# A change to a kernel

A Trainium2 kernel in Tile. Each change is traced through the code before it is run; then its result is given, and at the end why.

## The inputs

From the reference program:

~~~python
D_MODEL = 1024
BATCH = 1
SEQ = 256
DEPTH = 2
HEAD_DIM = 64
BLOCK = 128
WINDOW = 128
A_Q_HEADS = 8
A_KV_HEADS = 2
A_GROUP = A_Q_HEADS // A_KV_HEADS
B_HEADS = 4
B_V_DIM = 2 * HEAD_DIM
D_FF = 2816
RMS_EPS = 1e-6
NEG_INF = -1e30
A_Q_COLS = A_Q_HEADS * HEAD_DIM
A_KV_COLS = A_KV_HEADS * HEAD_DIM
B_QK_COLS = B_HEADS * 2 * HEAD_DIM
B_V_COLS = B_HEADS * B_V_DIM
IN_COLS = A_Q_COLS + 2 * A_KV_COLS + 2 * B_QK_COLS + B_V_COLS
MIX_WIDTH = A_Q_COLS + B_V_COLS
SPLITS = list(np.cumsum([A_Q_COLS, A_KV_COLS, A_KV_COLS, B_QK_COLS, B_QK_COLS]))
kernel_name = "hybrid_swa_sink_diffattn_alibi_macaron"
_drawn_inputs = setup_inputs
def setup_inputs(seed: int = 0) -> dict:
    key = jax.random.key(seed)
    ks = jax.random.split(key, 24)
    f32 = jnp.float32
    def nrm(k, shape, scale):
        return jax.random.normal(k, shape, f32) * scale
    def gain(k, shape):
        return 1.0 + 0.02 * jax.random.normal(k, shape, f32)
    return {
        "x": jax.random.normal(ks[0], (BATCH, SEQ, D_MODEL), f32),
        "ffn1_norm": gain(ks[1], (DEPTH, D_MODEL)),
        "ffn1_w_gate": nrm(ks[2], (DEPTH, D_MODEL, D_FF), D_MODEL ** -0.5),
        "ffn1_w_up": nrm(ks[3], (DEPTH, D_MODEL, D_FF), D_MODEL ** -0.5),
        "ffn1_w_down": nrm(ks[4], (DEPTH, D_FF, D_MODEL), D_FF ** -0.5),
        "mix_norm": gain(ks[5], (DEPTH, D_MODEL)),
        "w_in": nrm(ks[6], (DEPTH, D_MODEL, IN_COLS), D_MODEL ** -0.5),
        "sink": nrm(ks[7], (DEPTH, A_Q_HEADS), 0.5),
        "lam_q1": nrm(ks[8], (DEPTH, HEAD_DIM), 0.1),
        "lam_k1": nrm(ks[9], (DEPTH, HEAD_DIM), 0.1),
        "lam_q2": nrm(ks[10], (DEPTH, HEAD_DIM), 0.1),
        "lam_k2": nrm(ks[11], (DEPTH, HEAD_DIM), 0.1),
        "diff_subln": gain(ks[12], (DEPTH, B_V_DIM)),
        "w_out": nrm(ks[13], (DEPTH, MIX_WIDTH, D_MODEL), MIX_WIDTH ** -0.5),
        "ffn2_norm": gain(ks[14], (DEPTH, D_MODEL)),
        "ffn2_w_gate": nrm(ks[15], (DEPTH, D_MODEL, D_FF), D_MODEL ** -0.5),
        "ffn2_w_up": nrm(ks[16], (DEPTH, D_MODEL, D_FF), D_MODEL ** -0.5),
        "ffn2_w_down": nrm(ks[17], (DEPTH, D_FF, D_MODEL), D_FF ** -0.5),
        "final_norm": gain(ks[18], (D_MODEL,)),
    }
def setup_inputs(seed=0):
    import zlib
    import numpy as np
    out = dict(_drawn_inputs(seed))
    spreads = {}
    factors = {'ffn1_norm': 4.012,
     'sink': 47.0,
     'lam_q1': 2.725,
     'diff_subln': 18.475,
     'ffn2_norm': 5.64,
     'final_norm': 8.422,
     'lam_k2': 4.095}
    for name, (base, spread) in spreads.items():
        noise = np.random.default_rng([zlib.crc32(name.encode()), seed]).standard_normal(out[name].shape)
        drawn = base * np.exp(spread * noise) if base else spread * noise
        out[name] = __import__('jax').numpy.asarray(drawn.astype(out[name].dtype))
    for name, factor in factors.items():
        out[name] = (out[name] * factor).astype(out[name].dtype)
    return out
~~~

## The kernel

This version passes the check below. Parts that the changes do not touch are left out, as marked.

~~~python
import math
from contextlib import ExitStack
import concourse.bass as bass
import concourse.tile as tile
from concourse import mybir
from concourse.masks import make_identity
from concourse._compat import with_exitstack
F32 = mybir.dt.float32
F32R = mybir.dt.float32r
AF = mybir.ActivationFunctionType
ALU = mybir.AluOpType
P = 128
D = 1024
S = 256
DEPTH = 2
FF = 2816
KC = D // P
FC = FF // P
NGRP = FF // 512
HB = 4
EPS = 1e-6
QA, KA, VA, QB, KB, VB = 0, 512, 640, 768, 1280, 1792
BIG = 1e33
# ... lines 24 to 35 stand in the diff
    tp = ctx.enter_context(tc.tile_pool(name="tp", bufs=1))
    ps = ctx.enter_context(tc.tile_pool(name="ps", bufs=1, space=bass.MemoryType.PSUM))
    uid = [0]
    def nm_(s):
        uid[0] += 1
        return f"{s}_{uid[0]}"
    def bank():
        return ps.tile([P, 512], F32, tag="ps", bufs=8, name=nm_("ps"))
    def halves(b):
        return b.rearrange("p (a n) -> p a n", a=2)
    def blk(dt=F32R):
        return s4.tile([P, 2, 512], dt, tag="s4", name=nm_("s4"))
# ... lines 48 to 57 stand in the diff
        def __init__(self, kn, n, moves, key=None, prep=None, src=None, free=None, behind=None):
            self.kn, self.n, self.moves, self.prep = kn, n, moves, prep
            self.behind = behind
            self.key = object() if key is None else key
            self.src = self.key if src is None else src
            self.free = [self.src] if free is None else free
    specs = []
    raws = {}
# ... lines 66 to 68 left out
    def rows(w, c0, n, k0=0, kn=None):
        kn = (w.shape[0] // P if kn is None else kn)
        return w[k0 * P:(k0 + kn) * P, c0:c0 + n].rearrange("(k p) n -> p k n", p=P)
    def plain(w, c0, n, k0=0, kn=None, **how):
# ... lines 73 to 75 left out
    def seven(wg, wu, c0, downs):
# ... lines 77 to 80 left out
        def gather(k, to):
            def add():
                pool.dma_start(raws[to], w[k], accum_op=ALU.add)
            return add
        def plus(x, to):
            def prep():
                for h in (0, 2):
                    x_, t_ = [raws[i][:, h:h + 2] for i in (x, to)]
                    dve.tensor_tensor(t_, t_, x_, op=ALU.add)
            return prep
        def both(*fs):
            def prep():
                for f_ in fs:
                    f_()
# ... lines 95 to 105 left out
    def emit_dma(i):
        s = specs[i]
        raws[s.key] = raw = wp.tile([P, s.kn, s.n], F32, tag="raw", bufs=N_RAW, name=nm_("raw"))
        for dst, src in s.moves(raw):
            if i > 1:
                sp.dma_start(dst, src)
            else:
                for k in range(s.kn):
                    sp.dma_start(dst[:, k:k + 1], src[:, k:k + 1])
                    yield
        if s.behind is not None:
            s.behind()
    def emit_split(i):
        s = specs[i]
        kn, n, raw = s.kn, s.n, raws[s.src]
        hi = wp.tile([P, kn, n], F32R, tag="whi", bufs=N_HI, name=nm_("whi"))
        lo = wp.tile([P, kn, n], F32R, tag="wlo", bufs=N_LO, name=nm_("wlo"))
        loaded[i] = (hi, lo)
        cuts = [0, kn // 2, kn] if i > 1 and (i not in fine or kn < 4) else [kn * j // 4 for j in range(5)]
        for a, b in zip(cuts, cuts[1:]):
            if n == D:
                views = [(t[0][:, a:b, c:c + 512], t[1][:, a:b, c:c + 512], t[2][:, a:b, c:c + 512])
                         for t in [(raw, hi, lo)] for c in (0, 512)]
            elif i not in paired:
                views = [(raw[:, a:b], hi[:, a:b], lo[:, a:b])]
            else:
                views = [(raw.rearrange("p k (s c d) -> p c k s d", s=2, c=2)[:, c, a:b],
                          hi.rearrange("p k (c s d) -> p c k s d", s=2, c=2)[:, c, a:b],
                          lo.rearrange("p k (c s d) -> p c k s d", s=2, c=2)[:, c, a:b]) for c in range(2)]
            for r_, h_, l_ in views:
                act.copy(h_, r_)
                dve.tensor_tensor(l_, r_, f(h_), op=ALU.subtract)
            if i < 2:
                yield
        for k in s.free:
            raws.pop(k)
    def emit_early(i):
# ... lines 143 to 169 stand in the diff
            down = lambda g, h: plain(wd[l], h * 512, 512, 4 * g, 4)
            for k0 in (0, 4):
                specs.extend(plain(w[l], 0, 512, k0, 4) for w in (wg, wu))
            for g in range(1, NGRP):
                downs = [down(g - 1, h) for h in range(2)]
                if g in SEVEN:
                    specs.extend(seven(wg[l], wu[l], g * 512, downs))
                else:
                    specs.extend(plain(w[l], g * 512, 512, k0, 4) for w in (wg, wu) for k0 in (0, 4))
                    specs.extend(downs)
            for k0 in (0, 4):
                def gu_moves(t, k0=k0, ws=(wg[l], wu[l])):
                    return [(t[:, :, h * 256:h * 256 + 256], rows(w, FF - 256, 256, k0, 4)) for h, w in enumerate(ws)]
                specs.append(Step(4, 512, gu_moves))
# ... lines 184 to 189 left out
        for c0 in (KB, KB + 256, QB, QB + 256):
            specs.append(plain(wi, c0, 256))
        specs.append(plain(wi, KA, 256))
        for c in range(2):
            def qa_moves(t, c=c, wi=wi):
                return [(t[:, :, h * P:(h + 1) * P], rows(wi, QA + h * 256 + c * P, P)) for h in range(2)]
            paired.add(len(specs))
            specs.append(Step(KC, 256, qa_moves))
        for k0 in (0, 4):
            specs.append(plain(wi, VB, 512, k0, 4))
        wo = w_out[l]
        for k0 in (4, 6):
            specs.append(plain(wo, 0, D, k0, 2))
        for k0 in (0, 2):
            def o_moves(t, k0=k0, wo=wo):
                return [(t[g * 64:g * 64 + 64], wo[g * 256 + k0 * 64:g * 256 + (k0 + 2) * 64].rearrange("(k p) n -> p k n", p=64))
                        for g in range(2)]
            specs.append(Step(2, D, o_moves))
        fine.update(range(mixed + 2, len(specs)))
# ... lines 209 to 215 stand in the diff
        def squares(self, t, c, n):
# ... lines 217 to 244 stand in the diff
            def make(x, y, op):
                v = tmp().rearrange("p a (c s) -> p (a c) s", c=2)
                dve.tensor_tensor(v, x, y, op=op)
                sm = blk().rearrange("p a (c s) -> p (a c) s", c=2)
                act.copy(sm[:, :, 0:P], v)
                dve.tensor_tensor(sm[:, :, P:S], v, f(sm[:, :, 0:P]), op=ALU.subtract)
                self.sm.append(sm)
                return v
            s1 = make(b1, t1, ALU.subtract)
            s2 = make(s1, t0, ALU.add)
            make(t1, t0, ALU.subtract)
            make(b0, s2, ALU.subtract)
        def quarter(self, t, b):
            def of(k):
                xv = self.xs[2 * b + k // 2][:, k % 2]
                return xv[:, t * P:(t + 1) * P], xv[:, S + t * P:S + (t + 1) * P]
            return of
        def summed(self, i):
            return lambda k: (self.sm[i][:, k, 0:P], self.sm[i][:, k, P:S])
        def stats(self, n=512):
            ms = tmp("ms", 2, (P, 2))
            dve.tensor_reduce(ms, self.ss.rearrange("p t (h q) -> p t h q", q=n // 256)[:, :, :, 0],
                              axis=mybir.AxisListType.X, op=ALU.add)
            dve.tensor_scalar(ms, ms, 1.0 / D, EPS, op0=ALU.mult, op1=ALU.add)
            self.r = tmp("r", 2, (P, 2))
            pool.tensor_tensor(self.r, ms, mhalf[:, 0:2], op=ALU.pow)
            self.hr = tmp("hr", 2, (P, 2))
            dve.tensor_scalar_mul(self.hr, self.r, 0.5)
        def spread(self, sl):
# ... lines 274 to 287 stand in the diff
        for e in early:
            next(e)
    ones = const.tile([P, P], F32, name="ones")
    pool.memset(ones, 1.0)
    mhalf = const.tile([P, 8], F32, name="mhalf")
    pool.memset(mhalf, -0.5)
    gcol = const.tile([P, NG], F32, name="gcol")
    gsl = bank()
    pe.transpose(gsl[:, 0:16], grow1, ident[:16, :16])
# ... lines 297 to 312 stand in the diff
    qscA = const.tile([P, 4], F32, name="qscA")
    qscB = const.tile([P, 4], F32, name="qscB")
# ... lines 315 to 362 stand in the diff
        act.activation(lex, lsum, AF.Exp)
        dve.tensor_tensor(nlam, lex[:, 1], lex[:, 0], op=ALU.subtract)
        for l in range(DEPTH):
            dve.tensor_scalar_add(nlam[:, l:l + 1], nlam[:, l:l + 1], -lam_init[l])
            dve.tensor_scalar_mul(gsub[:, l:l + 1], gcol[:, 48 + l:49 + l], 1.0 - lam_init[l])
    def tokens(accs, xs, w, k0, ks=range(4), first=0, last=KC - 1, order=None):
        hi, lo = w
        for k, t in (order or [(k, t) for k in ks for t in range(2)]):
# ... lines 371 to 379 stand in the diff
    def bc(r, n=2):
        return r.unsqueeze(1).to_broadcast([P, n, S])
    KALL = [(k, k) for k in range(KC)]
    def narrow(acc, w, j, xs, kcs, first, last):
        hi, lo = w
        for i, (wk, xk) in enumerate(kcs):
# ... lines 386 to 399 stand in the diff
        norm.spread(bank())
        return sls
    def ngroup(norm, w):
        sl = halves(bank())
        for j in range(2):
            narrow(sl[:, j], w, j, norm.xs, KALL, True, True)
        return sl
# ... lines 407 to 460 stand in the diff
            u2 = put(flat(), p6, m1, ALU.subtract)
            u3 = put(flat(), p7, u2, ALU.add)
# ... lines 463 to 471 stand in the diff
            up(h, u3, g1, 1)
            p3 = prod(norm.summed(3))
            put(u2, u2, p3, ALU.add)
# ... lines 475 to 495 stand in the diff
        def down(hT, g, h, w):
            tokens(accs[h], [None] * (2 * g) + hT, w, 4 * g, last=(FC - 1, G4 - 1) if final and h else FC - 1)
        gs, us = [bank(), bank()], [bank(), bank()]
        if before is None:
            before = norm.late
# ... lines 501 to 536 stand in the diff
    def ffn_end(parts, last):
        accs, hT, rest = parts
        hT = [None] * (2 * (NGRP - 1)) + hT
        hE = []
        w = {0: weights()}
        def group(h, order, a=None, c=slice(None), first=0):
            tokens(a or accs[h], hT, [t[:, :, c] for t in w[h]], G4, first=first, last=last[h], order=order)
        def tail(h, order=BY_TOKENS, a=None, c=slice(None)):
            tokens(a or accs[h], [None] * (2 * NGRP) + hE, [t[:, h, :, c] for t in w["rest"]], 4 * NGRP, last=last[h], order=order)
        group(0, [(k, t) for k in range(3) for t in range(2)])
# ... lines 547 to 553 stand in the diff
        res = Residual(nxt, parts[0])
        group(1, [(0, t) for t in range(2)])
        tail(0)
# ... lines 557 to 564 stand in the diff
        nxt.late = res.late
    def mix(l, norm, nxt_norm):
        kbs = {}
        den_b = tmp("den_b", 1, (P, HB, 4))
        den_a = tmp("den_a", 1, (P, 4, 4))
        def k_finish(t, n, names):
            kt = blk()
            split(kt[:, :n], t[:, :n])
            for i in range(n):
                kbs[names[i]] = kt[:, i]
        def rmul(sl):
            t = tmp()
            dve.tensor_tensor(t, sl, bc(norm.R), op=ALU.mult)
# ... lines 578 to 586 left out
        def scores(q, kb, dist, slopes, init, den):
            sl = [bank(), bank()]
# ... lines 589 to 607 left out
        def soft_b(h, q):
            den = den_b[:, h]
            e, _ = scores(q, kbs["b", h], distB, [slopeB[h]] * 2, [3e38] * 4, den)
            d2 = den.rearrange("p (t a) -> p a t", a=2)
            r = tmp("rc", 4, (P, 2))
            dve.reciprocal(r, d2[:, 1])
            dve.scalar_tensor_tensor(r, in0=r, scalar=nlam[:, l:l + 1], in1=d2[:, 0], op0=ALU.mult, op1=ALU.mult)
            for t in range(2):
                dve.scalar_tensor_tensor(e[:, t, 0:256], in0=e[:, t, 256:512], scalar=r[:, t:t + 1],
                                         in1=e[:, t, 0:256], op0=ALU.mult, op1=ALU.add)
            return e
        def soft_a(c, q):
            ns = nsnk[:, l, c].rearrange("p t s -> p (t s)")
            den = den_a[:, c]
            e, negm = scores(q, kbs["a"], distA, [slopeA[c], slopeA[c + 4]], [ns[:, n:n + 1] for n in range(4)], den)
            es = tmp("es", 4, (P, 4))
            dve.tensor_tensor(es, negm, snk[:, l, c].rearrange("p t s -> p (t s)"), op=ALU.add)
            act.activation(es, es, AF.Exp)
# ... lines 626 to 631 stand in the diff
        q1 = q_finish(ngroup(norm, weights()), [qscB[:, 2:3], qscB[:, 3:4]])
        a_b = [soft_b(0, q0[0]), soft_b(1, q0[1])]
        tkv = rmul(ngroup(norm, weights()))
        k_finish(tkv, 1, ["a"])
        a_b += [soft_b(2, q1[0]), soft_b(3, q1[1])]
        qA0 = q_finish(ngroup(norm, weights()), [qscA[:, 0:1], qscA[:, 1:2]])
        vsl = halves(bank())
        vA = tmp("vA", 1, (P, 2, P))
        for kc in range(2):
            pe.transpose(vsl[:, kc, 0:P], tkv[:, 1, kc * P:(kc + 1) * P], ident)
        act.copy(vA, vsl[:, :, 0:P])
        qA1 = q_finish(ngroup(norm, weights()), [qscA[:, 2:3], qscA[:, 3:4]])
        p_a = [soft_a(0, qA0[0]), soft_a(1, qA0[1])]
        def keys_first(pick):
            out_ = blk(F32)
            for kc in range(2):
                tsl = bank()
# ... lines 649 to 659 left out
        for k0 in (0, 4):
            hi, lo = weights()
            for k in range(4):
                kk = k0 + k
                xv = norm.xs[kk // 2][:, kk % 2]
                for t in range(2):
                    xh, xl = xv[:, t * P:(t + 1) * P], xv[:, S + t * P:S + (t + 1) * P]
# ... lines 667 to 669 left out
            if k0 == 0:
                p_a += [soft_a(2, qA1[0]), soft_a(3, qA1[1])]
                aT.append(keys_first_b(1))
                pT = [keys_first_a(0)]
        act.activation(vB[:, 0], vsl[0], AF.Copy, scale=norm.r[:, 0:1])
        dve.tensor_scalar_mul(vB[:, 1], vsl[1], norm.r[:, 1:2])
        for c in range(1, 4):
            pT.append(keys_first_a(c))
        oT = [blk() for _ in range(4)]
        osl = [bank() for _ in range(2)]
        for t in range(2):
            for h in range(HB):
                for kc in range(2):
                    c0 = (h % 2) * 256 + t * P
                    pe.matmul(osl[t][:, h * P:(h + 1) * P], lhsT=aT[h // 2][:, kc, c0:c0 + P],
                              rhs=vB[:, kc, h * P:(h + 1) * P], start=kc == 0, stop=kc == 1)
        def turned(o):
# ... lines 687 to 693 stand in the diff
            ss = tmp("ss", 1, (P, 2, HB))
            for t in range(2):
                sq = tmp().rearrange("p a n -> p (a n)")
                act.activation(sq, osl[t], AF.Square)
                dve.tensor_reduce(ss[:, t], sq.rearrange("p (h d) -> p h d", h=HB), axis=mybir.AxisListType.X, op=ALU.add)
            d1 = den_b.rearrange("p h (t a) -> p a t h", a=2)[:, 0]
            dd = tmp("dd", 1, (P, 2, HB))
            dve.scalar_tensor_tensor(dd, in0=d1, scalar=EPS, in1=d1, op0=ALU.mult, op1=ALU.mult)
            dve.scalar_tensor_tensor(ss, in0=ss, scalar=1.0 / P, in1=dd, op0=ALU.mult, op1=ALU.add)
            rb = tmp("rb", 1, (P, 2, HB))
            pool.tensor_tensor(rb.rearrange("p t h -> p (t h)"), ss.rearrange("p t h -> p (t h)"), mhalf, op=ALU.pow)
            on = blk(F32)
            for t in range(2):
                dve.tensor_tensor(on[:, t].rearrange("p (h d) -> p h d", h=HB), osl[t].rearrange("p (h d) -> p h d", h=HB),
                                  rb[:, t].unsqueeze(2).to_broadcast([P, HB, P]), op=ALU.mult)
            for hp, src in enumerate(turned(on)):
                dst = oT[2 + hp]
                act.activation(dst[:, :, 0:S], src, AF.Copy, scale=gsub[:, l:l + 1])
                dve.scalar_tensor_tensor(dst[:, :, S:512], in0=src, scalar=gsub[:, l:l + 1], in1=f(dst[:, :, 0:S]),
                                         op0=ALU.mult, op1=ALU.subtract)
        oa = [bank() for _ in range(2)]
        for t in range(2):
            for c in range(4):
                if (t, c) == (1, 2):
                    norm_b()
# ... lines 719 to 725 stand in the diff
        oan = blk(F32)
        for t in range(2):
            dve.tensor_tensor(oan[:, t].rearrange("p (c a d) -> p c a d", c=4, a=2),
                              oa[t].rearrange("p (c a d) -> p c a d", c=4, a=2),
                              ra[:, :, 2 * t:2 * t + 2].unsqueeze(3).to_broadcast([P, 4, 2, 64]), op=ALU.mult)
        accs = [[bank(), bank()] for _ in range(2)]
# ... lines 732 to 753 stand in the diff
    fss = const.tile([P, 2, 4], F32, name="fss")
    gf = []
    def final_gain():
        gf.append(blk(F32))
        sp.dma_start(gf[0].rearrange("p a n -> p (a n)"), nf.partition_broadcast(P))
        pool.memset(fss, 0.0)
    for l in range(DEPTH):
        final = l == DEPTH - 1
# ... lines 762 to 769 stand in the diff
        if not final:
            norm = Norm((l + 1) * 8)
            ffn_close(parts, norm)
    def close(t, c0, n, acc):
        xv = xk[:, t, c0:c0 + n]
        dve.tensor_tensor(xv, acc, xv, op=ALU.add)
        jk = tmp().rearrange("p a n -> p (a n)")
        act.activation(jk[:, :n], xv, AF.Square, accum_out=fss[:, t, c0 // 256:c0 // 256 + 1])
        if c0 == 0:
            pool.tensor_tensor(xv, xv, gf[0][:, 0], op=ALU.mult)
    def finish(t):
        rf = tmp("rf", 2, (P, 1))
        dve.tensor_reduce(rf, fss[:, t], axis=mybir.AxisListType.X, op=ALU.add)
        dve.tensor_scalar(rf, rf, 1.0 / D, EPS, op0=ALU.mult, op1=ALU.add)
# ... lines 784 to 789 left out
    accs = parts[0]
    group, tail = ffn_end(parts, ((FC - 1), FC - 1))
    dve.tensor_tensor(xk[:, 1, 512:D], xk[:, 1, 512:D], accs[1][1], op=ALU.add)
    group(1, [(k, 0) for k in range(2)])
# ... lines 794 to 796 left out
    group(1, [(k, 0) for k in (2, 3)])
# ... lines 798 to 800 left out
    for c in (0, 256):
        acc = bank()[:, 0:256]
        cols = slice(c, c + 256)
        group(1, [(k, 1) for k in range(4)], [None, acc], cols, G4)
# ... lines 805 to 811 left out
def kernel(**inputs):
# ... lines 813 to 819 left out
    for name in _INS:
        a = _np.ascontiguousarray(inputs[name])
        arrays[f"in_{name}_dram"] = a
        args.append(nc.dram_tensor(f"in_{name}_dram", a.shape, _mybir.dt.from_np(a.dtype), kind="ExternalInput").ap())
    for i, (shape, dtype) in enumerate(_OUTS):
        dt = _mybir.dt.from_np(_np.dtype(dtype))
        args.append(nc.dram_tensor(f"out_{i}_dram", shape, dt, kind="ExternalOutput").ap())
# ... lines 827 to 831 left out
~~~

## The check

Each version is built for the chip and then run in the instruction-level simulator with its race detector on. The run must end, and the outputs must be finite and agree with the reference within bounds. A version can fail by a data race, a semaphore race, a deadlock, NaN or inf, wrong values, a read of memory that it has not written, or a refusal by the build. The simulator fills memory that was never written with NaN and refuses most reads of bytes that still belong to an earlier tile. Tile gives a tile its slot at its first write; tiles of one tag take their slots in the order in which the code first writes them, while other ready work may be reordered; a deadlock over slots is found when the kernel is built.

## Change 1, to the kernel above

~~~diff
--- before.py
+++ after.py
@@ -24,12 +24,25 @@
 LOOK, AHEAD = 2, 8
 N_RAW, N_HI, N_LO = 6, 3, 3
 N_S4 = 16
-SEVEN = (1, 3, 4)
+SEVEN = ()
 @with_exitstack
 def trunk(ctx: ExitStack, tc: tile.TileContext, x, n1, g1, u1, d1, nm, w_in, sink,
           lq1, lk1, lq2, lk2, subln, w_out, n2, g2, u2, d2, nf, out):
     nc = tc.nc
-    pe, act, dve, pool, sp = nc.tensor, nc.scalar, nc.vector, nc.gpsimd, nc.sync
+    pool, sp = nc.gpsimd, nc.sync
+    class Kept:
+        def __init__(self, eng):
+            self.eng = eng
+        def __getattr__(self, name):
+            issue = getattr(self.eng, name)
+            def call(*a, **k):
+                ins = issue(*a, **k)
+                if kept[0]:
+                    tc.keep_in_program_order(ins)
+                return ins
+            return call
+    kept = [True]
+    pe, act, dve = Kept(nc.tensor), Kept(nc.scalar), Kept(nc.vector)
     const = ctx.enter_context(tc.tile_pool(name="const", bufs=1))
     wp = ctx.enter_context(tc.tile_pool(name="wp", bufs=1))
     s4 = ctx.enter_context(tc.tile_pool(name="s4", bufs=N_S4))
@@ -48,10 +61,6 @@
     def tmp(tag="tmp", bufs=5, shape=(P, 2, 256), dt=F32):
         return tp.tile(list(shape), dt, tag=tag, bufs=bufs, name=nm_(tag))
     f = lambda t: t.bitcast(F32)
-    def mm(*a, **k):
-        tc.keep_in_program_order(pe.matmul(*a, **k))
-    def flip(*a):
-        tc.keep_in_program_order(pe.transpose(*a))
     def urgent():
         return tc.high_priority(300)
     class Step:
@@ -143,27 +152,30 @@
         yield from emit_dma(i)
         yield from emit_split(i)
     at = dict(use=0, dma=2, prep=2, split=2)
-    def weights():
+    def ahead(n):
+        n = min(n, len(specs) - 1)
+        while True:
+            if at["split"] <= n and at["prep"] > at["split"]:
+                for _ in emit_split(at["split"]):
+                    pass
+                at["split"] += 1
+            elif at["prep"] <= min(n + 1, len(specs) - 1) and at["dma"] > at["prep"] and \
+                    (specs[at["prep"]].prep is None or at["split"] >= at["prep"]):
+                if specs[at["prep"]].prep is not None:
+                    specs[at["prep"]].prep()
+                at["prep"] += 1
+            elif at["dma"] < min(at["use"] + AHEAD, len(specs)) and (specs[at["dma"]].moves is None or len(raws) < N_RAW):
+                if specs[at["dma"]].moves is not None:
+                    for _ in emit_dma(at["dma"]):
+                        pass
+                at["dma"] += 1
+            else:
+                break
+    def weights(look=LOOK):
         i = at["use"]
         at["use"] += 1
         if i > 1:
-            while True:
-                if at["split"] <= min(i + LOOK, len(specs) - 1) and at["prep"] > at["split"]:
-                    for _ in emit_split(at["split"]):
-                        pass
-                    at["split"] += 1
-                elif at["prep"] <= min(i + LOOK + 1, len(specs) - 1) and at["dma"] > at["prep"] and \
-                        (specs[at["prep"]].prep is None or at["split"] >= at["prep"]):
-                    if specs[at["prep"]].prep is not None:
-                        specs[at["prep"]].prep()
-                    at["prep"] += 1
-                elif at["dma"] < min(i + AHEAD, len(specs)) and (specs[at["dma"]].moves is None or len(raws) < N_RAW):
-                    if specs[at["dma"]].moves is not None:
-                        for _ in emit_dma(at["dma"]):
-                            pass
-                    at["dma"] += 1
-                else:
-                    break
+            ahead(i + look)
         return loaded.pop(i)
     for l in range(DEPTH):
         def ffn_specs(wg, wu, wd):
@@ -209,7 +221,7 @@
         ffn_specs(g2, u2, d2)
     xk = const.tile([P, 2, D], F32, name="xk")
     class Norm:
-        def __init__(self, g0, sums=True):
+        def __init__(self, g0, sums=len(SEVEN) > 0):
             self.g0, self.xs, self.sums = g0, [], sums
             self.xg = []
             self.ss = tmp("nss", 2, (P, 2, 4))
@@ -217,28 +229,27 @@
             j_ = tmp("junk", 1, (P, 512))
             act.activation(j_[:, :n], xk[:, t, c:c + n], AF.Square, accum_out=self.ss[:, t, c // 256:c // 256 + 1])
         def pair(self, j):
+            self.operands(j, self.turn(j))
+        def turn(self, j):
             sl = halves(bank())
             for i in range(2):
                 for t in range(2):
-                    flip(sl[:, i, t * P:(t + 1) * P], xk[:, t, (2 * j + i) * P:(2 * j + i + 1) * P], ident)
-            with urgent():
-                self.operands(j, sl)
+                    pe.transpose(sl[:, i, t * P:(t + 1) * P], xk[:, t, (2 * j + i) * P:(2 * j + i + 1) * P], ident)
+            return sl
+        def operands(self, j, sl):
+            xs = blk()
+            self.xs.append(xs)
+            for i in range(2):
+                g = gcol[:, self.g0 + 2 * j + i:self.g0 + 2 * j + i + 1]
+                act.activation(xs[:, i, 0:S], sl[:, i], AF.Identity, scale=g)
+                dve.scalar_tensor_tensor(xs[:, i, S:512], in0=sl[:, i], scalar=g, in1=f(xs[:, i, 0:S]),
+                                         op0=ALU.mult, op1=ALU.subtract)
             if self.sums:
                 if j % 2 == 0:
                     self.xg.append(blk(F32).rearrange("p a (c s) -> p (a c) s", c=2))
                 for i in range(2):
                     act.activation(self.xg[j // 2][:, j % 2 * 2 + i], sl[:, i], AF.Identity,
                                    scale=gcol[:, self.g0 + 2 * j + i:self.g0 + 2 * j + i + 1])
-                if j == 3:
-                    self.make_sums()
-        def operands(self, j, sl):
-            xs = blk()
-            self.xs.append(xs)
-            for i in range(2):
-                g = gcol[:, self.g0 + 2 * j + i:self.g0 + 2 * j + i + 1]
-                self.last_act = act.activation(xs[:, i, 0:S], sl[:, i], AF.Identity, scale=g)
-                self.last = dve.scalar_tensor_tensor(xs[:, i, S:512], in0=sl[:, i], scalar=g, in1=f(xs[:, i, 0:S]),
-                                                     op0=ALU.mult, op1=ALU.subtract)
         def make_sums(self):
             (t0, t1), (b0, b1) = [(t[:, :, 0:P], t[:, :, P:S]) for t in self.xg]
             self.sm = []
@@ -274,14 +285,14 @@
             dg = tmp("dg", 1, (P, S))
             for t in range(2):
                 dve.tensor_scalar_mul(dg[:, t * P:(t + 1) * P], ident, self.r[:, t:t + 1])
-            mm(sl[:, 0:S], lhsT=ones, rhs=dg, start=True, stop=True)
+            pe.matmul(sl[:, 0:S], lhsT=ones, rhs=dg, start=True, stop=True)
             self.R = tmp("R", 1, (P, S))
             act.copy(self.R, sl[:, 0:S])
     NG = 6 * KC + 2
     grow1 = const.tile([16, P], F32, name="grow1")
     ident = const.tile([P, P], F32, name="ident")
     make_identity(nc, ident)
-    pool.dma_start(grow1, n1.rearrange("l (k p) -> (l k) p", p=P))
+    sp.dma_start(grow1, n1.rearrange("l (k p) -> (l k) p", p=P))
     early = [emit_early(0), emit_early(1)]
     for j in range(4):
         act.dma_start(xk[:, :, j * 256:(j + 1) * 256], x[0].rearrange("(t p) d -> p t d", p=P)[:, :, j * 256:(j + 1) * 256])
@@ -297,16 +308,27 @@
     dve.tensor_copy(gcol[:, 0:16], gsl[:, 0:16])
     norm = Norm(0)
     def take_x(k):
-        if k < 4:
-            norm.pair(k)
-            for e in early * 2 if k < 2 else ():
+        g, u = early
+        if k == 0:
+            for j in (0, 1):
+                sl = norm.turn(j)
+                next(g)
+                norm.operands(j, sl)
+                next(u)
+        elif k == 1:
+            for e in (g, u, g, u):
                 next(e)
-        else:
-            with tc.issue_after(norm.last_act.ins):
-                for t in range(2):
-                    for h in range(2):
-                        norm.squares(t, h * 512, 512)
+            norm.pair(2)
+            ahead(2)
+            norm.pair(3)
+        elif k == 2:
+            ahead(3)
+            for t in range(2):
+                for h in range(2):
+                    norm.squares(t, h * 512, 512)
             norm.stats()
+            if norm.sums:
+                norm.make_sums()
     grow = const.tile([NG - 16, P], F32, name="grow")
     distB = const.tile([P, 2, S], F32, name="distB")
     distA = const.tile([P, 2, S], F32, name="distA")
@@ -315,48 +337,45 @@
     snk = const.tile([P, DEPTH, 4, 2, 2], F32, name="snk")
     snk_in = const.tile([P, DEPTH * 8], F32, name="snk_in")
     nsnk = const.tile([P, DEPTH, 4, 2, 2], F32, name="nsnk")
-    lams = []
     lsum = const.tile([P, 2, DEPTH], F32, name="lsum")
     nlam = const.tile([P, DEPTH], F32, name="nlam")
     gsub = const.tile([P, DEPTH], F32, name="gsub")
     slopeA = [2.0 ** -(h + 1) for h in range(8)]
     slopeB = [2.0 ** -(2 * (h + 1)) for h in range(4)]
     lam_init = [0.8 - 0.6 * math.exp(-0.3 * l) for l in range(DEPTH)]
+    dist_i = s4.tile([P, 2, S], mybir.dt.int32, tag="s4", name="dist_i")
+    lams = blk(F32)
+    lin = lams[:, 0].rearrange("p (i d) -> p i d", i=4)
+    lpr = lams[:, 1, 0:2 * DEPTH * 64].rearrange("p (i d) -> p i d", i=2)
+    for i, g in enumerate((nm, n2)):
+        pool.dma_start(grow[i * 16:(i + 1) * 16], g.rearrange("l (k p) -> (l k) p", p=P))
+    pool.dma_start(grow[32:34], subln)
+    pool.dma_start(snk_in, sink.rearrange("l h -> (l h)").partition_broadcast(P))
+    for i, a in enumerate((lq1, lk1, lq2, lk2)):
+        pool.dma_start(lin[:, i], a.rearrange("l d -> (l d)").partition_broadcast(P))
+    pool.iota(dist_i.rearrange("p a b -> p (a b)"), pattern=[[P, 2], [-1, S]], base=0, channel_multiplier=1)
+    for c in range(4):
+        pool.memset(qscA[0:64, c:c + 1], -0.125 / slopeA[c])
+        pool.memset(qscA[64:128, c:c + 1], -0.125 / slopeA[c + 4])
+        pool.memset(qscB[:, c:c + 1], -0.125 / slopeB[c])
+    sv = snk_in.rearrange("p (l s c) -> p l c s", l=DEPTH, s=2)
+    for t in range(2):
+        for l in range(DEPTH):
+            pool.tensor_copy(snk[:, l, :, t, :], sv[:, l])
+    pool.tensor_scalar(nsnk.rearrange("p a b c d -> p (a b c d)"), snk.rearrange("p a b c d -> p (a b c d)"),
+                       -1.0, 0.0, op0=ALU.mult, op1=ALU.add)
+    for i in range(2):
+        pool.tensor_tensor(lpr[:, i], lin[:, 2 * i], lin[:, 2 * i + 1], op=ALU.mult)
     def attention_constants():
-        for i, g in enumerate((nm, n2)):
-            pool.dma_start(grow[i * 16:(i + 1) * 16], g.rearrange("l (k p) -> (l k) p", p=P))
-        pool.dma_start(grow[32:34], subln)
         gsl = bank()
         pe.transpose(gsl[:, 0:NG - 16], grow, ident[:NG - 16, :NG - 16])
         dve.tensor_copy(gcol[:, 16:NG], gsl[:, 0:NG - 16])
-        dist_i = tmp("junk", 1, (P, 512), mybir.dt.int32)
-        pool.iota(dist_i, pattern=[[P, 2], [-1, S]], base=0, channel_multiplier=1)
         dflat = distB.rearrange("p a b -> p (a b)")
         aflat = distA.rearrange("p a b -> p (a b)")
-        dve.tensor_copy(aflat, dist_i)
+        dve.tensor_copy(aflat, dist_i.rearrange("p a b -> p (a b)"))
         dve.scalar_tensor_tensor(dflat, in0=aflat, scalar=-1.0, in1=aflat, op0=ALU.mult, op1=ALU.max)
         dve.tensor_scalar(aflat, dflat, 128.5, BIG, op0=ALU.is_gt, op1=ALU.mult)
         dve.tensor_tensor(aflat, aflat, dflat, op=ALU.add)
-        for c in range(4):
-            pool.memset(qscA[0:64, c:c + 1], -0.125 / slopeA[c])
-            pool.memset(qscA[64:128, c:c + 1], -0.125 / slopeA[c + 4])
-            pool.memset(qscB[:, c:c + 1], -0.125 / slopeB[c])
-        pool.dma_start(snk_in, sink.rearrange("l h -> (l h)").partition_broadcast(P))
-        sv = snk_in.rearrange("p (l s c) -> p l c s", l=DEPTH, s=2)
-        for t in range(2):
-            for l in range(DEPTH):
-                pool.tensor_copy(snk[:, l, :, t, :], sv[:, l])
-        pool.tensor_scalar(nsnk.rearrange("p a b c d -> p (a b c d)"), snk.rearrange("p a b c d -> p (a b c d)"),
-                           -1.0, 0.0, op0=ALU.mult, op1=ALU.add)
-        lams.append(blk(F32))
-        lin = lams[0][:, 0].rearrange("p (i d) -> p i d", i=4)
-        for i, a in enumerate((lq1, lk1, lq2, lk2)):
-            pool.dma_start(lin[:, i], a.rearrange("l d -> (l d)").partition_broadcast(P))
-    def make_lam():
-        lin = lams[0][:, 0].rearrange("p (i d) -> p i d", i=4)
-        lpr = lams[0][:, 1, 0:2 * DEPTH * 64].rearrange("p (i d) -> p i d", i=2)
-        for i in range(2):
-            pool.tensor_tensor(lpr[:, i], lin[:, 2 * i], lin[:, 2 * i + 1], op=ALU.mult)
         dve.tensor_reduce(lsum.rearrange("p a b -> p (a b)"),
                           lpr.rearrange("p a (l d) -> p (a l) d", l=DEPTH), axis=mybir.AxisListType.X, op=ALU.add)
         lex = const.tile([P, 2, DEPTH], F32, name="lex")
@@ -371,9 +390,9 @@
             kk = k0 + k
             xv = xs[kk // 2][:, kk % 2]
             xh, xl = xv[:, t * P:(t + 1) * P], xv[:, S + t * P:S + (t + 1) * P]
-            mm(accs[t], lhsT=xh, rhs=hi[:, k], start=kk == first, stop=False)
-            mm(accs[t], lhsT=xl, rhs=hi[:, k], start=False, stop=False)
-            mm(accs[t], lhsT=xh, rhs=lo[:, k], start=False, stop=kk == (last if isinstance(last, int) else last[t]))
+            pe.matmul(accs[t], lhsT=xh, rhs=hi[:, k], start=kk == first, stop=False)
+            pe.matmul(accs[t], lhsT=xl, rhs=hi[:, k], start=False, stop=False)
+            pe.matmul(accs[t], lhsT=xh, rhs=lo[:, k], start=False, stop=kk == (last if isinstance(last, int) else last[t]))
     def split(dst, src, scale=None):
         act.copy(dst[:, :, 0:S], src)
         dve.tensor_tensor(dst[:, :, S:512], src, f(dst[:, :, 0:S]), op=ALU.subtract)
@@ -386,14 +405,13 @@
             wh = hi[:, wk, j * P:(j + 1) * P]
             wl = lo[:, wk, j * P:(j + 1) * P]
             xv = xs[xk // 2][:, xk % 2]
-            mm(acc, lhsT=wh, rhs=xv[:, 0:S], start=first and i == 0 and j == 0, stop=False)
-            mm(acc, lhsT=wh, rhs=xv[:, S:512], start=False, stop=False)
-            mm(acc, lhsT=wl, rhs=xv[:, 0:S], start=False, stop=last and i == len(kcs) - 1 and j == 1)
+            pe.matmul(acc, lhsT=wh, rhs=xv[:, 0:S], start=first and i == 0 and j == 0, stop=False)
+            pe.matmul(acc, lhsT=wh, rhs=xv[:, S:512], start=False, stop=False)
+            pe.matmul(acc, lhsT=wl, rhs=xv[:, 0:S], start=False, stop=last and i == len(kcs) - 1 and j == 1)
     def first_groups(norm, ws):
         sls = [halves(bank()) for _ in ws]
         for k in range(0, KC, 2):
-            if k:
-                norm.late(k // 2 + 1)
+            norm.late(k // 2)
             for w, sl in zip(ws, sls):
                 for j in range(2):
                     narrow(sl[:, j], w, j, norm.xs, KALL[k:k + 2], k == 0, k == KC - 2)
@@ -407,54 +425,57 @@
     class Residual:
         def __init__(self, nxt, accs):
             self.nxt, self.accs = nxt, accs
-        def add(self, h, t):
-            xv = xk[:, t, h * 512:(h + 1) * 512]
-            with urgent():
-                dve.tensor_tensor(xv, xv, self.accs[h][t], op=ALU.add)
-        def turn(self, h):
-            for j in (2 * h, 2 * h + 1):
-                self.nxt.pair(j)
+        def add(self, h, t, c=None):
+            a, b = (0, 512) if c is None else (c * 256, c * 256 + 256)
+            xv = xk[:, t, h * 512 + a:h * 512 + b]
+            dve.tensor_tensor(xv, xv, self.accs[h][t][:, a:b], op=ALU.add)
+        def squares(self, h):
             for t in range(2):
                 self.nxt.squares(t, h * 512, 512)
         def late(self, k):
-            if k == 2:
-                self.turn(1)
-            elif k == 3:
+            if k == 1:
+                self.nxt.pair(2)
+                self.nxt.pair(3)
+                self.squares(1)
+            elif k == 2:
                 self.nxt.stats()
+                if self.nxt.sums:
+                    self.nxt.make_sums()
     def ffn(norm, aside=None, before=None, final=False):
-        def gate(acc, t):
-            g = tmp().rearrange("p a n -> p (a n)")
-            n = acc.shape[1]
-            with urgent():
-                act.activation(g[:, :n], acc, AF.Silu, scale=norm.r[:, t:t + 1])
-            return g[:, :n]
+        def silu(out_, acc, t):
+            act.activation(out_, acc, AF.Silu, scale=norm.r[:, t:t + 1])
+            return out_
+        def gate(gs):
+            g = []
+            for t in range(2):
+                n = gs[t].shape[1]
+                g.append(silu(tmp().rearrange("p a n -> p (a n)")[:, :n], gs[t], t))
+            return g
         def up(h, acc, g, t):
             n = acc.shape[1]
-            with urgent():
-                dve.scalar_tensor_tensor(h[:, t, :n], in0=acc, scalar=norm.hr[:, t:t + 1], in1=g, op0=ALU.mult, op1=ALU.mult)
+            dve.scalar_tensor_tensor(h[:, t, :n], in0=acc, scalar=norm.hr[:, t:t + 1], in1=g, op0=ALU.mult, op1=ALU.mult)
+        def hidden(g, us):
+            h = blk(F32)
+            for t in range(2):
+                up(h, us[t], g[t], t)
+            return h
         def prod(xo):
             hi, lo = weights()
             acc = bank()
             for k in range(4):
                 xh, xl = xo(k)
-                mm(acc, lhsT=xh, rhs=hi[:, k], start=k == 0, stop=False)
-                mm(acc, lhsT=xl, rhs=hi[:, k], start=False, stop=False)
-                mm(acc, lhsT=xh, rhs=lo[:, k], start=False, stop=k == 3)
+                pe.matmul(acc, lhsT=xh, rhs=hi[:, k], start=k == 0, stop=False)
+                pe.matmul(acc, lhsT=xl, rhs=hi[:, k], start=False, stop=False)
+                pe.matmul(acc, lhsT=xh, rhs=lo[:, k], start=False, stop=k == 3)
             return acc
         def by_seven(h, g):
             flat = lambda: tmp().rearrange("p a n -> p (a n)")
             def put(o, x, y, op):
-                with urgent():
-                    dve.tensor_tensor(o, x, y, op=op)
+                dve.tensor_tensor(o, x, y, op=op)
                 return o
-            def silu(g, t):
-                with urgent():
-                    act.activation(g, g, AF.Silu, scale=norm.r[:, t:t + 1])
-                return g
             p1 = prod(norm.quarter(0, 0))
             m1 = flat()
-            with urgent():
-                act.copy(m1, p1)
+            act.copy(m1, p1)
             p7 = prod(norm.summed(2))
             hT = turn(h, 2)
             p6 = prod(norm.summed(1))
@@ -463,9 +484,11 @@
             down(hT, g - 1, 0, weights())
             h = blk(F32)
             p2 = prod(norm.quarter(0, 1))
-            g0 = silu(put(m1, p2, m1, ALU.add), 0)
+            g0 = put(m1, p2, m1, ALU.add)
+            silu(g0, g0, 0)
             p4 = prod(norm.quarter(1, 1))
-            g1 = silu(put(flat(), p4, u3, ALU.subtract), 1)
+            g1 = put(flat(), p4, u3, ALU.subtract)
+            silu(g1, g1, 1)
             p5 = prod(norm.summed(0))
             put(u3, u3, p5, ALU.subtract)
             put(u2, u2, p5, ALU.subtract)
@@ -475,21 +498,15 @@
             up(h, u2, g0, 0)
             down(hT, g - 1, 1, weights())
             return h
-        def hidden(gs, us):
-            h = blk(F32)
-            for t in range(2):
-                up(h, us[t], gate(gs[t], t), t)
-            return h
         def turn(hs, n):
             out_ = []
             for i in range(n):
                 sl = halves(bank())
                 for c in range(2):
                     for t in range(2):
-                        flip(sl[:, c, t * P:(t + 1) * P], hs[:, t, (2 * i + c) * P:(2 * i + c + 1) * P], ident)
+                        pe.transpose(sl[:, c, t * P:(t + 1) * P], hs[:, t, (2 * i + c) * P:(2 * i + c + 1) * P], ident)
                 hb = blk()
-                with urgent():
-                    split(hb, sl)
+                split(hb, sl)
                 out_.append(hb)
             return out_
         accs = [[bank(), bank()] for _ in range(2)]
@@ -501,36 +518,37 @@
         before(0)
         ws = (weights(), weights())
         for k in (0, 2):
-            before(k // 2 + 1)
+            if k:
+                before(1)
             for sl, w in zip((gs, us), ws):
                 tokens(sl, norm.xs, w, 0, (k, k + 1))
-        before(3)
-        for sl in (gs, us):
-            tokens(sl, norm.xs, weights(), 4)
-        before(4)
-        h = hidden(gs, us)
-        for g in range(1, NGRP):
-            if g == 3 and aside is not None:
-                with tc.issue_after(norm.last.ins):
-                    aside()
-            if g in SEVEN:
-                h = by_seven(h, g)
+        before(2)
+        tokens(gs, norm.xs, weights(), 4)
+        g = gate(gs)
+        tokens(us, norm.xs, weights(), 4)
+        h = hidden(g, us)
+        for n in range(1, NGRP):
+            if n == 3 and aside is not None:
+                aside()
+            if n in SEVEN:
+                h = by_seven(h, n)
                 continue
             gs = [bank(), bank()]
             tokens(gs, norm.xs, weights(), 0)
             hT = turn(h, 2)
             tokens(gs, norm.xs, weights(), 4)
+            g = gate(gs)
             us = [bank(), bank()]
             for k0 in (0, 4):
                 tokens(us, norm.xs, weights(), k0)
-            h = hidden(gs, us)
+            h = hidden(g, us)
             for hh in range(2):
-                down(hT, g - 1, hh, weights())
+                down(hT, n - 1, hh, weights())
         gu = [bank(), bank()]
         tokens(gu, norm.xs, weights(), 0)
         hT = turn(h, 2)
         tokens(gu, norm.xs, weights(), 4)
-        h = hidden([b[:, 0:256] for b in gu], [b[:, 256:512] for b in gu])
+        h = hidden(gate([b[:, 0:256] for b in gu]), [b[:, 256:512] for b in gu])
         return accs, hT, lambda: turn(h, 1)
     BY_TOKENS = [(k, t) for t in range(2) for k in range(2)]
     G4 = 4 * (NGRP - 1)
@@ -547,7 +565,7 @@
         hE.extend(rest())
         group(0, [(3, t) for t in range(2)])
         w["rest"] = [t.rearrange("p k (h n) -> p h k n", h=2) for t in weights()]
-        w[1] = weights()
+        w[1] = weights(LOOK - 1)
         return group, tail
     def ffn_close(parts, nxt):
         group, tail = ffn_end(parts, (FC - 1, G4 + 3))
@@ -557,8 +575,12 @@
         for t in range(2):
             res.add(0, t)
         tail(1)
-        group(1, [(k, t) for k in (1, 2) for t in range(2)])
-        res.turn(0)
+        group(1, [(1, t) for t in range(2)])
+        for j in range(2):
+            nxt.pair(j)
+        res.squares(0)
+        group(1, [(2, t) for t in range(2)])
+        ahead(at["use"] + LOOK - 1)
         group(1, [(3, t) for t in range(2)])
         for t in range(2):
             res.add(1, t)
@@ -626,6 +648,7 @@
             dve.tensor_tensor(den, den, es, op=ALU.add)
             return e
         s0, s1 = first_groups(norm, (weights(), weights()))
+        kept[0] = False
         k_finish(rmul(s0), 2, [("b", 0), ("b", 1)])
         k_finish(rmul(s1), 2, [("b", 2), ("b", 3)])
         q0 = q_finish(ngroup(norm, weights()), [qscB[:, 0:1], qscB[:, 1:2]])
@@ -687,7 +710,7 @@
             tsl = [bank(), bank()]
             for c in range(4):
                 for t in range(2):
-                    flip(tsl[c // 2][:, (c % 2) * 256 + t * P:(c % 2) * 256 + (t + 1) * P],
+                    pe.transpose(tsl[c // 2][:, (c % 2) * 256 + t * P:(c % 2) * 256 + (t + 1) * P],
                                  o[:, t, c * P:(c + 1) * P], ident)
             return [halves(b) for b in tsl]
         def norm_b():
@@ -719,7 +742,7 @@
                 for a in range(2):
                     for kc in range(2):
                         c0 = a * 256 + t * P
-                        mm(oa[t][:, c * P + a * 64:c * P + a * 64 + 64], lhsT=pT[c][:, kc, c0:c0 + P],
+                        pe.matmul(oa[t][:, c * P + a * 64:c * P + a * 64 + 64], lhsT=pT[c][:, kc, c0:c0 + P],
                                   rhs=vA[:, kc, a * 64:a * 64 + 64], start=kc == 0, stop=kc == 1)
         ra = tmp("ra", 1, (P, 4, 4))
         dve.reciprocal(ra, den_a)
@@ -732,22 +755,27 @@
         res = Residual(nxt_norm, accs)
         def out_part(w, k0, h, order=None):
             tokens(accs[h], oT, [t.rearrange("p k (h n) -> p h k n", h=2)[:, h] for t in w], k0, range(2), 4, 3, order)
+        kept[0] = True
         w = weights()
         for h in range(2):
             out_part(w, 4, h)
         for cp, src in enumerate(turned(oan)):
             split(oT[cp], src)
+        for k0 in (6, 0):
+            w = weights()
+            for h in range(2):
+                out_part(w, k0, h)
         w = weights()
-        for h in range(2):
-            out_part(w, 6, h)
-        ws = [weights(), weights()]
-        out_part(ws[0], 0, 0)
-        out_part(ws[1], 2, 0, BY_TOKENS)
-        for t in range(2):
-            res.add(0, t)
-        out_part(ws[0], 0, 1)
-        res.turn(0)
-        out_part(ws[1], 2, 1, BY_TOKENS)
+        out_part(w, 2, 0, BY_TOKENS)
+        for c in range(2):
+            for t in range(2):
+                res.add(0, t, c)
+        out_part(w, 2, 1, [(0, 0), (1, 0)])
+        nxt_norm.pair(0)
+        out_part(w, 2, 1, [(0, 1)])
+        nxt_norm.pair(1)
+        out_part(w, 2, 1, [(1, 1)])
+        res.squares(0)
         for t in range(2):
             res.add(1, t)
         nxt_norm.late = res.late
@@ -762,8 +790,6 @@
         parts = ffn(norm, attention_constants, take_x) if l == 0 else ffn(norm)
         norm_m = Norm(16 + l * 8, False)
         ffn_close(parts, norm_m)
-        if l == 0:
-            make_lam()
         norm2 = Norm(32 + l * 8)
         mix(l, norm_m, norm2)
         parts = ffn(norm2, final_gain if final else None, final=final)
~~~

### Trace

1. Hunks in order.
   - `SEVEN = ()`, so `by_seven` and `seven` are no longer reached.
   - `Kept` wraps tensor, scalar and vector. Each instruction goes through `tc.keep_in_program_order` while `kept[0]` is True.
   - `mm` and `flip` are gone.
   - The loop in `weights` becomes `ahead(n)`, and `weights(look=LOOK)` calls `ahead(i + look)`. Tags: raw (6), whi (3), wlo (3).
   - `Norm`: `sums` defaults to False, and `pair` is split into `turn` and `operands` (one ps bank and one s4 tile each).
   - `grow1` is loaded from sp.
   - `take_x` has stages 0, 1 and 2.
   - Constants move to the front, with `dist_i` and `lams` in s4.
   - `first_groups` calls `norm.late(k // 2)` for every k.
   - `Residual` gets half-column adds, `squares` and a new `late`.
   - `ffn`: gate, hidden and before are reordered.
   - `ffn_end` takes `weights(LOOK - 1)`. `ffn_close` interleaves pairs 0 and 1 and calls `ahead(at["use"] + LOOK - 1)`.
   - `mix`: `kept[0]` goes False after `first_groups` and True before the output projection, whose order changes.
   - `make_lam` is gone, its work folded in elsewhere.

2. Names. `mm` and `flip` disappear, and every printed use is replaced. `urgent` stays defined. `norm.last` and `last_act` are dropped along with their printed users. Lines 589 to 607, 649 to 659 and others are left out, so nothing is claimed about them.

3. Early generators. The x loop calls `next` four times on each, which issues four DMAs each. `take_x(0)` then advances g and u twice, and `take_x(1)` twice more, giving four split pieces of `kn = 4`. Does the first matmul read an unsplit piece? `tokens(..., (0, 1))` reads `hi[:, 0]` and `hi[:, 1]`, which stage 0 wrote. Pieces 2 and 3 come in `before(1)`, ahead of `tokens(..., (2, 3))`. The values are there. The generators never reach `raws.pop`, so keys 0 and 1 stay in `raws`; four other raws can still be in flight.

4. Pairs in the first ffn. Stage 0 makes xs[0] and xs[1]; stage 1 makes xs[2] and xs[3]. `tokens(gs, norm.xs, weights(), 4)` reads the latter two after `before(2)`. `stats` follows all four `squares`. With `sums` False, `make_sums` is not entered and `xg` is unused.

5. Constants. `lin` is written by four pool DMAs and `lpr` by the pool multiply. The vector engine reads `lpr` in `attention_constants`. `dist_i` is int32 `[P, 2, 256]`, written by iota and copied to `aflat`. `snk_in` is loaded before its copies. All these pool operands are in SBUF. Two s4 slots stay held until the third group; with four xs that is 6 of 16, plus h and hT.

6. Now the whi slots, since scalar copies can no longer be overtaken. `emit_split` writes `hi` with `act.copy(h_, r_)`, and N_HI is 3. In steady state `weights()` for step i emits split i+2. Tiles i, i+1 and i+2 fill the three slots, and i+2 takes the slot of i-1, whose matmuls are already in the code. At the start, splits 0 and 1 are live, `ahead(2)` takes the third slot, and `ahead(3)` comes after both first tiles' matmuls. No stall there.

7. `ffn_end`, calling its first weight step a:
   - `weights()` emits up to a+2.
   - The rest tile is a+1 and emits up to a+3, after group 0 finished a.
   - `weights(LOOK - 1)` takes a+2 and asks only for a+3, so nothing new is split while a+1 is still needed.
   - In `ffn_close`, both tails finish a+1. `ahead(at["use"] + LOOK - 1)` is then `ahead(a+4)`, and split a+4 takes a+1's slot.
   - `group(1, [(3, t) ...])` finishes a+2.

   This balances. Live afterwards: a+3 and a+4.

8. `mix` begins with `first_groups(norm, (weights(), weights()))`. Python evaluates both calls first.
   - First call, i = a+3: `ahead(a+5)`. Split a+5 takes a+2's slot, and its matmuls are already emitted. Live: a+3, a+4, a+5.
   - Second call, i = a+4: `ahead(a+6)`. Split a+6 is a fourth hi tile, so it needs the slot of a+3.

   Could split a+6 be held back? It needs `prep` and `dma` beyond a+6. The DMA limit is `use + AHEAD` = a+13, and four raws fit beside the two stuck keys, so both counters are past it. These specs are plain, with `prep` None. The split is emitted, with `kept[0]` still True.

9. What releases a+3? Its matmuls run in `first_groups` over k = 0, 2, 4, 6. For k = 4, `narrow` reads `norm.xs[2]`; for k = 6, `norm.xs[3]`. Did `ffn_close` make those? It calls `nxt.pair(j)` for j in range(2) only. xs[2] and xs[3] come from `late(1)`, called at k = 2, that is `self.nxt.pair(2)` and `pair(3)`. Their high halves are `act.activation(xs[:, i, 0:S], ...)`, emitted after the split of a+6 and kept in program order behind it on the scalar engine.

10. The cycle: `act.copy` into hi(a+6) waits for the last PE reader of hi(a+3). That matmul, at k = 6, waits for xs[3]. The scalar activation producing xs[3] stands behind the `act.copy`. The wlo tag closes the same ring on vector: the lo(a+6) subtract waits for lo(a+3), and the `scalar_tensor_tensor` for xs[3] stands behind it. In the old version neither scalar nor vector work was kept in order, so pair 2 and 3 operands could pass the blocked copy. `kept[0] = False` comes one line too late to matter.

11. Does the same pattern block ffn2 at `ws = (weights(), weights())`? Its first tile b is read at k = 0..3 only, which needs xs[0] and xs[1], already made in `mix`. The PE transposes of `pair(2)` and `pair(3)` sit between, but they need xk adds emitted earlier and free banks: four for gs and us plus two. PE reaches the readers of b without later scalar work. No ring there, so step 10 is peculiar to `first_groups`.

12. Remaining places. `Residual.add(0, t, c)` covers columns 0 to 511 in two halves before `pair(0)` and `pair(1)` transpose them. The output order k0 = 4, 6, 0, 2 keeps `first` = 4 and `last` = 3, and both halves reach k = 3. No wrong values appear.

13. Weighing. The ring in step 10 holds on every schedule that honours the kept order and three slots, already in layer 0's mix. No earlier fault was found. Slot deadlocks are found when the kernel is built, so a deadlock is the forecast. The residual doubt is how strictly `keep_in_program_order` binds.

Verdict before the run: it deadlocks (chance of passing: 7 in 100).

### Result

The version deadlocked.

~~~text
DeadlockException: Deadlock detected!
Tile whi_208_1513 (needed by I-1515, InstTensorCopy from kernel.py::39) is waiting for a slot of tag 'whi' of pool 'wp' (bufs=3); all of that tag's slots are held by whi_190_1404, whi_199_1480, whi_205_1500.
Tile raw_237_1756 (needed by I-1757, InstDMACopy from kernel.py::120) is waiting for a slot of tag 'raw' of pool 'wp' (bufs=6); all of that tag's slots are held by raw_187_1370, raw_192_1410, raw_201_1486, raw_207_1510, raw_210_1523, raw_231_1681.
If the tiles on a line above must be live at the same time, raise bufs= for their tag or give some of them another tag.
  line 853, in kernel: with _tile.TileContext(nc, schedule_with_timeline_sim=True) as tc:
~~~

## Trying a fix

Step 10 found this ring. whi_208 is its split a+6; holders whi_190, whi_199 and whi_205 are a+3, a+4 and a+5, requested before `first_groups` runs. raw_237 waits behind raw_187, which the blocked split still has to read. The second call's look-ahead must drop by one.

~~~diff
--- before.py
+++ after.py
@@ -648,5 +648,5 @@
             dve.tensor_tensor(den, den, es, op=ALU.add)
             return e
-        s0, s1 = first_groups(norm, (weights(), weights()))
+        s0, s1 = first_groups(norm, (weights(), weights(LOOK - 1)))
         kept[0] = False
         k_finish(rmul(s0), 2, [("b", 0), ("b", 1)])
~~~

The second call now asks only for a+5, already split, so the activations for xs[2] and xs[3] have no blocked copy before them. The next `weights()` emits a+6 and a+7, after the last matmuls of a+3 and a+4; three hi and three lo slots suffice. The pair at the start of `ffn` needs only operands made earlier. The remaining risk is a hidden fault in later mixed kept and free regions or in left-out lines, so passing is likely but not certain. Chance of passing: 77 in 100.

The patched version passed the check.

The pass confirms that the early split of a+6 set off the ring, and that the unchanged pair in `ffn` builds without one; the patched version was not run on a chip. The patch removes the ring and leaves `Kept` and every other line of the change as they were. The split of a+6 is now written after the last readers of a+3, and after `kept[0] = False`, so its copies are no longer kept in program order. No other printed place needs mending.

## Why change 1 failed

The deciding rule comes from the code and the stated slot rule: three `whi` slots, taken at first write in code order, plus kept program order on the scalar engine. The older code kept order only for `mm` and `flip`, so the operand writes of pairs 2 and 3 could pass a blocked copy.

On a chip. The build stops while the instructions are being ordered, so no program exists and nothing reaches a chip.

The trace in hindsight. Steps 8 to 10 decide the case and hold: the fourth hi tile, the late pairs and the kept scalar order.

The first result settles step 13's doubt: `keep_in_program_order` does bind the scalar copies. Step 10's second ring, through `wlo`, is argued soundly, but the message does not name it, and the same patch removes it. Step 11's finding that ffn2 is free of the ring stands: the patched version leaves that line as it was and passes. Step 2 left lines 589 to 607 and 649 to 659 open, and the verdict did not rest on them.

To carry over. When a change puts an engine's instructions into program order, recount each rotating tag at every place that fetches several tiles before the last use of the first. If the prefetched tiles exceed the slots, check whether the oldest tile's last reader needs work written later on that same engine.
